# A change to a kernel

A Trainium2 kernel in Tile for eight cores. Each change is traced through the code before it is run; then its result is given, and at the end why.

## The inputs

From the reference program:

~~~python
D_MODEL = 2048
BATCH = 1
SEQ = 512
DEPTH = 1
CHUNK = 64
SSM_WIDTH = D_MODEL // 2
SSM_GROUP = 16
SSM_GROUPS = SSM_WIDTH // SSM_GROUP
SSM_STATE = 64
SSM_DT_MIN = 0.001
SSM_DT_MAX = 0.1
GDN_HEADS = 8
GDN_DK = 128
GDN_DV = 128
GDN_KDIM = GDN_HEADS * GDN_DK
GDN_VDIM = GDN_HEADS * GDN_DV
GDN_CONV_CH = 2 * GDN_KDIM + GDN_VDIM
CONV_WIDTH = 4
GDN_DT_MIN = 0.001
GDN_DT_MAX = 0.1
GDN_A_MAX = 16.0
FFN_HIDDEN = -(-8 * D_MODEL // (3 * 256)) * 256
IN_SIZES = (SSM_WIDTH, GDN_KDIM, GDN_KDIM, GDN_VDIM, GDN_VDIM, GDN_HEADS, GDN_HEADS, D_MODEL, D_MODEL)
PROJ_IN = sum(IN_SIZES)
DEEPNORM_ALPHA = (2 * DEPTH) ** 0.25
DEEPNORM_BETA = (8 * DEPTH) ** -0.25
LN_EPS = 1e-5
NORM_EPS = 1e-6
kernel_name = 'hybrid_s5_gdn_deepnorm_adaln'
_first_inputs = setup_float32
_narrow_inputs = setup_float32
~~~

The reference program's inputs, by name, type and shape, before any split over the cores:

~~~text
x: bfloat16 [1, 512, 2048]
c: bfloat16 [1, 2048]
w_ada: bfloat16 [1, 2048, 12288]
b_ada: bfloat16 [1, 12288]
w_in: bfloat16 [1, 2048, 9232]
ssm_lam_re: bfloat16 [1, 64, 64]
ssm_lam_im: bfloat16 [1, 64, 64]
ssm_log_dt: bfloat16 [1, 64]
ssm_b_re: bfloat16 [1, 64, 64, 16]
ssm_b_im: bfloat16 [1, 64, 64, 16]
ssm_c_re: bfloat16 [1, 64, 16, 64]
ssm_c_im: bfloat16 [1, 64, 16, 64]
ssm_d: bfloat16 [1, 1024]
ssm_w_glu: bfloat16 [1, 1024, 1024]
ssm_b_glu: bfloat16 [1, 1024]
gdn_conv_w: bfloat16 [1, 4, 3072]
gdn_a_log: bfloat16 [1, 8]
gdn_dt_bias: bfloat16 [1, 8]
gdn_norm_w: bfloat16 [1, 128]
w_up_ssm: bfloat16 [1, 1024, 2048]
w_up_gdn: bfloat16 [1, 1024, 2048]
w_mix_out: bfloat16 [1, 2048, 2048]
ln1_g: bfloat16 [1, 2048]
ln1_b: bfloat16 [1, 2048]
ffn_w_in: bfloat16 [1, 2048, 11264]
ffn_w_out: bfloat16 [1, 5632, 2048]
ln2_g: bfloat16 [1, 2048]
ln2_b: bfloat16 [1, 2048]
~~~

## The kernel

This version passes the check below. Parts that the changes do not touch are left out, as marked.

~~~python
import numpy as np
import ml_dtypes
import concourse.bass as bass
from concourse import mybir
from concourse.kernels.custom_comms.mesh import tile_mesh_einops_device
BF = mybir.dt.bfloat16
I32 = mybir.dt.int32
F32 = mybir.dt.float32
AF = mybir.ActivationFunctionType
OP = mybir.AluOpType
RG = [list(range(8))]
ALPHA = 2.0 ** 0.25
LN_EPS = 1e-5
def input_shard_spec():
    s8 = ("core_a", "core_b", "hbm")
    return {
        "ssm_lam_re": (None, s8, None), "ssm_lam_im": (None, s8, None), "ssm_log_dt": (None, s8),
        "ssm_b_re": (None, s8, None, None), "ssm_b_im": (None, s8, None, None),
        "ssm_c_re": (None, s8, None, None), "ssm_c_im": (None, s8, None, None),
        "ssm_d": (None, s8), "ssm_w_glu": (None, None, s8), "ssm_b_glu": (None, s8),
        "gdn_a_log": (None, s8), "gdn_dt_bias": (None, s8),
        "w_up_ssm": (None, None, s8), "w_up_gdn": (None, None, s8), "w_mix_out": (None, s8, None),
        "ffn_w_out": (None, s8, None),
    }
def _constants():
    i = np.arange(128)
    ident = np.eye(128)
    negm = np.where(i[None, :] >= i[:, None], 0.0, -1e30)
    levels = []
# ... lines 30 to 36 left out
    for r in range(8):
        for t in range(16):
            for a in range(2):
                for h in range(2):
                    sel[r * 16 + t, a, h, h * 32 + a * 16 + t] = 1.0
    cb = np.concatenate([ident, negm, swap, bd, sel.reshape(128, 256)] + levels, axis=1)
    U = (i[:, None] <= i[None, :]).astype(np.float32)
    gm = ((i[:, None] // 16) == np.arange(8)[None, :]).astype(np.float32)
# ... lines 45 to 54 left out
    mult = np.tile(np.concatenate([np.arange(64), np.arange(9)])[None, :], (128, 1))
    cf = np.concatenate([U, gm, sg1, -sg1, pair, dif, mult], axis=1).astype(np.float32)
    return cb.astype(ml_dtypes.bfloat16), cf
def kernel(tc, ins, outs):
    nc = tc.nc
    pid = nc.partition_id()
    V, A, G, T = nc.vector, nc.scalar, nc.gpsimd, nc.tensor
    out = outs[0]
    x_in = ins["x"][0]
    cb_np, cf_np = _constants()
    cb_d = nc.inline_tensor(cb_np, name="const_bf")
    cf_d = nc.inline_tensor(cf_np, name="const_f32")
    def act(o, i, f, bias=0.0, scale=1.0):
        return A.activation(o, i, f, bias=bias, scale=scale)
    def tt(o, a, b, op, eng=None):
        return (eng or V).tensor_tensor(out=o, in0=a, in1=b, op=op)
    def ts(o, a, s1, op0, s2=None, op1=None, eng=None):
        kw = {} if op1 is None else {"op1": op1}
        return (eng or V).tensor_scalar(out=o, in0=a, scalar1=s1, scalar2=s2, op0=op0, **kw)
    def stt(o, a, s, b, op0, op1):
        return V.scalar_tensor_tensor(out=o, in0=a, scalar=s, in1=b, op0=op0, op1=op1)
    def after(inst, first):
        tc.add_manual_dep(inst.ins, first.ins.name,
                          mybir.DependencyInfo(mybir.DependencyClass.Sync, mybir.DependencyReason.DATA), reason="order of loads")
    def follow(inst, first):
        tc.add_manual_dep(inst.ins, first.ins.name,
                          mybir.DependencyInfo(mybir.DependencyClass.NoSync, mybir.DependencyReason.DATA), reason="order of issue")
    with tc.sbuf_pool(name="cst", bufs=1) as cp, tc.sbuf_pool(name="one", bufs=1) as sp, \
            tc.sbuf_pool(name="k16", bufs=1) as p16, tc.sbuf_pool(name="k4", bufs=1) as p4, \
            tc.psum_pool(name="pbig", bufs=2) as pb, tc.psum_pool(name="pfill", bufs=2) as pf, \
            tc.psum_pool(name="psm", bufs=4) as pm:
        def big():
            return pb.tile([128, 512], F32, name="big")
        def fill():
            return pf.tile([128, 512], F32, name="fill")
        def sm(dt=F32):
            return pm.tile([128, 512 if dt == F32 else 1024], dt, name="sm" if dt == F32 else "smb", tag="sm")
        def S16(i, name):
            return p16.tile([128, 8192], BF, name=name, tag=f"s{i}")
        def S8(i, name):
            return p16.tile([128, 4096], BF, name=name, tag=f"s{i}")
        def S4(i, name):
            return p4.tile([128, 2048], BF, name=name, tag=f"q{i}")
        A.preload_act_table_set("natural_log_exp_and_others")
        xs = S4(0, "xs")[0:64, :]
        nc.sync.dma_start(out=xs, in_=x_in[bass.ds(pid * 64, 64), :])
        ada_src = ins["w_ada"][0].rearrange("(p k) (j x) -> p k j x", p=128, j=6)
        ada = [None] * 3
        def load_ada(q, slot):
            ada[q] = S16(slot, "ada")[:].rearrange("p (k x) -> p k x", k=16)
            return [nc.sync.dma_start(out=ada[q][:, :, j * 256:(j + 1) * 256],
                                      in_=ada_src[:, :, 2 * q + j, bass.ds(pid * 256, 256)]) for j in range(2)]
        c_t = sp.tile([128, 16], BF, name="c_t")
        idt = cp.tile([128, 128], BF, name="idt")
        nc.sync.dma_start(out=idt[:], in_=cb_d[:, 0:128])
        nc.sync.dma_start(out=c_t[:], in_=ins["c"][0].rearrange("(p k) -> p k", k=16))
        load_ada(0, 0)
        cb = cp.tile([128, cb_np.shape[1]], BF, name="cb")
        ident = idt[:]
        negm = cb[:, 128:256]
        swapm = cb[:, 256:384]
# ... lines 116 to 118 left out
        cf = cp.tile([128, cf_np.shape[1]], F32, name="cf")
        U = cf[:, 0:128]
# ... lines 121 to 126 left out
        rows = sp.tile([11, 384], BF, name="rows")
        V.memset(rows[:], 0.0)
        nc.sync.dma_start(out=rows[0:6, 0:256], in_=ins["b_ada"][0].rearrange("(j x) -> j x", j=6)[:, bass.ds(pid * 256, 256)])
        nc.sync.dma_start(out=rows[6:7, 0:128], in_=ins["gdn_norm_w"][0:1, :])
        nc.sync.dma_start(out=rows[6:7, 128:256], in_=ins["ssm_b_glu"][0:1, :])
        nc.sync.dma_start(out=rows[6:7, 256:384], in_=ins["ssm_d"][0:1, :])
        nc.sync.dma_start(out=rows[7:11, :].rearrange("k (s c) -> k s c", s=3),
                          in_=ins["gdn_conv_w"][0].rearrange("k (s x) -> k s x", s=3)[:, :, bass.ds(pid * 128, 128)])
        nc.sync.dma_start(out=cf[:], in_=cf_d[:, :])
        nc.sync.dma_start(out=cb[:], in_=cb_d[:, :])
        W = ins["w_in"][0].rearrange("(k p) c -> p k c", p=128)
        wqu = S16(4, "wqkvu")
        wqkv = wqu[:, 0:6144].rearrange("p (s k c) -> p s k c", s=3, k=16)
        wu = wqu[:, 6144:8192].rearrange("p (k c) -> p k c", k=16)
        alog = sp.tile([128, 2], BF, name="alog")
        ldt = sp.tile([128, 8], BF, name="ldt")
        lam8 = sp.tile([8, 2, 128], BF, name="lam8")
        b1 = sp.tile([128, 8, 16], BF, name="b1")
        cc1 = sp.tile([128, 128], BF, name="cc1")
        G.dma_start(out=ldt[:], in_=ins["ssm_log_dt"][0:1, :].to_broadcast([128, 8]))
        for s, nm in enumerate(("ssm_lam_re", "ssm_lam_im")):
            G.dma_start(out=lam8[:, s, 0:64], in_=ins[nm][0])
        G.dma_start(out=b1[0:64], in_=ins["ssm_b_re"][0].rearrange("g p h -> p g h"))
        G.dma_start(out=b1[64:128], in_=ins["ssm_b_im"][0].rearrange("g p h -> p g h"))
        G.dma_start(out=cc1[:, 0:64], in_=ins["ssm_c_re"][0].rearrange("g o p -> (g o) p"))
        G.dma_start(out=cc1[:, 64:128], in_=ins["ssm_c_im"][0].rearrange("g o p -> (g o) p"))
        G.dma_start(out=alog[:, 0:1], in_=ins["gdn_a_log"][0:1, :].to_broadcast([128, 1]))
        G.dma_start(out=alog[:, 1:2], in_=ins["gdn_dt_bias"][0:1, :].to_broadcast([128, 1]))
        epst = cp.tile([128, 5], F32, name="epst")
        V.memset(epst[:, 0:1], LN_EPS)
        V.memset(epst[:, 1:2], 1e-6)
        V.memset(epst[:, 2:3], 1.28e-10)
        V.memset(epst[:, 3:4], float(np.pi / 2))
        V.memset(epst[:, 4:5], LN_EPS / (ALPHA * ALPHA))
        onesb = cp.tile([128, 1], BF, name="onesb")
        V.memset(onesb[:], 1.0)
        c128 = cp.tile([128, 128], BF, name="c128")
        V.memset(c128[:], 1.0 / 128)
        c13 = cp.tile([128, 128], BF, name="c13")
        V.memset(c13[:], 2.0 ** -13)
        onesf = cp.tile([128, 128], F32, name="onesf")
        V.memset(onesf[:], 1.0)
        st = sp.tile([64, 4, 6], F32, name="st")
        for k in range(4):
            V.bn_stats(out=st[:, k, :], in_=xs[:, k * 512:(k + 1) * 512])
        mv = sp.tile([64, 2], F32, name="mv")
        V.bn_aggr(out=mv[:], in_=st[:].rearrange("p a b -> p (a b)"))
        rs1 = sp.tile([64, 1], F32, name="rs1")
        act(rs1[:], mv[:, 1:2], AF.Ln, bias=epst[0:64, 0:1])
        act(rs1[:], rs1[:], AF.Exp, scale=-0.5)
        xh = S4(1, "xh")[0:64, :]
        ts(xh, xs, mv[:, 0:1], OP.subtract, rs1[:], OP.mult)
        psx = sm(BF)
        for k in range(16):
            T.transpose(psx[:, k * 64:(k + 1) * 64], xh[:, k * 128:(k + 1) * 128], ident[0:64, 0:64])
        xT = sp.tile([128, 16, 64], BF, name="xT")
        first = V.tensor_copy(xT[:].rearrange("p a b -> p (a b)"), psx[:])
        xg = S16(3, "xg")[:].rearrange("p (r k t) -> p r k t", r=8, k=16)
        tile_mesh_einops_device(tc, xg, xT[:], repeat="R p k f -> S p R k f", replica_groups=RG)
        cs_f = sp.tile([128, 16], F32, name="cs_f")
        ts(cs_f[:], c_t[:], -1.0, OP.mult, 80.0, OP.min)
        act(cs_f[:], cs_f[:], AF.Exp)
        ts(cs_f[:], cs_f[:], 1.0, OP.add)
        V.reciprocal(cs_f[:], cs_f[:])
        cs = sp.tile([128, 16], BF, name="cs")
        tt(cs[:], cs_f[:], c_t[:], OP.mult)
        psr = sm(BF)
        for b in range(3):
            T.transpose(psr[:, b * 12:b * 12 + 11], rows[:, b * 128:(b + 1) * 128], ident[0:11, 0:11])
        cols = sp.tile([128, 3, 11], F32, name="cols")
        V.tensor_copy(cols[:], psr[:, 0:36].rearrange("p (b j) -> p b j", b=3)[:, :, 0:11])
        mods = sp.tile([128, 6, 2], F32, name="mods")
        def mod_part(q):
            pmod = fill()
            for j in range(2):
                for b in range(2):
                    o = j * 2 + b
                    for k in range(16):
                        T.matmul(pmod[:, o:o + 1], lhsT=ada[q][:, k, j * 256 + b * 128:j * 256 + (b + 1) * 128],
                                 rhs=cs[:, k:k + 1], start=(k == 0), stop=(k == 15))
            tt(mods[:, 2 * q:2 * q + 2, :], pmod[:, 0:4].rearrange("p (j b) -> p j b", j=2),
               cols[:, 0:2, 2 * q:2 * q + 2].rearrange("p b j -> p j b"), OP.add)
        mod_part(0)
        modg = sp.tile([128, 8, 4], F32, name="modg")
        tile_mesh_einops_device(tc, modg[:], mods[:, 0:2, :].rearrange("p j b -> p (j b)"),
                                repeat="R p f -> S p R f", replica_groups=RG)
        sc1 = sp.tile([128, 8, 2], F32, name="sc1")
        ts(sc1[:], modg[:, :, 2:4], 1.0, OP.add)
        h = S16(6, "h")[:].rearrange("p (k t) -> p k t", k=16)
        for k in range(16):
            r, b = k // 2, k % 2
            o = h[:, k, :].rearrange("p (r t) -> p r t", r=8)
            if k % 3 == 2:
                act(o, xg[:, :, k, :], AF.Identity, bias=modg[:, r, b:b + 1], scale=sc1[:, r, b:b + 1])
            else:
                h_last = ts(o, xg[:, :, k, :], sc1[:, r, b:b + 1], OP.mult, modg[:, r, b:b + 1], OP.add)
        prev = [first, first]
        def load(o, i, window=False):
            d = nc.sync.dma_start(out=o, in_=i)
            after(d, prev[-2] if window else first)
            if window:
                prev.append(d)
        wba16 = sp.tile([128, 16, 16], BF, name="wba16")
        load(wqkv[:, 1], W[:, :, bass.ds(pid * 128 + 2048, 128)])
        load(wba16[:], W[:, :, 5120:5136])
        load(wqkv[:, 0], W[:, :, bass.ds(pid * 128 + 1024, 128)])
        load(wqkv[:, 2], W[:, :, bass.ds(pid * 128 + 3072, 128)])
        with tc.sbuf_pool(name="k2", bufs=1) as p2, tc.sbuf_pool(name="k1", bufs=1) as p1:
            cnt = [0]
            def K2(name, dt=BF, tag=None):
                return p2.tile([128, 1024 if dt == BF else 512], dt, name=name, tag=tag or name)
            def K1(name, tag=None, bufs=1):
                return p1.tile([128, 512], BF, name=name, tag=tag or name, bufs=bufs)
            V.tensor_copy(lam8[:, :, 64:128], lam8[:, :, 0:64])
            pb2 = sm()
            T.matmul(pb2[:, 0:128], lhsT=swapm, rhs=b1[:].rearrange("p g h -> p (g h)"), start=True, stop=True)
            b2 = sp.tile([128, 8, 16], BF, name="b2")
            V.tensor_copy(b2[:].rearrange("p g h -> p (g h)"), pb2[:, 0:128])
            plam = sm(BF)
            for s in range(2):
                T.transpose(plam[:, s * 8:(s + 1) * 8], lam8[:, s, :], ident[0:8, 0:8])
            lam = sp.tile([128, 2, 8], F32, name="lam")
            V.tensor_copy(lam[:].rearrange("p a b -> p (a b)"), plam[:, 0:16])
            lr, li = lam[:, 0, :], lam[:, 1, :]
            def t8(nm, n=8):
                return sp.tile([128, n], F32, name=nm)
            dt = t8("dt")
            act(dt[:], ldt[:], AF.Exp)
            lrd, th, mag8 = t8("lrd"), t8("th"), t8("mag8")
            tt(lrd[:], lr, dt[:], OP.mult)
            tt(th[:], li, dt[:], OP.mult)
            kk = t8("kk")
            MAGIC = 12582912.0
            ts(kk[:], th[:], float(1 / (2 * np.pi)), OP.mult, MAGIC, OP.add)
# ... lines 261 to 286 left out
            def reduce(t, k):
                ts(k, t, float(1 / (2 * np.pi)), OP.mult, MAGIC, OP.add)
                ts(k, k, -MAGIC, OP.add)
                stt(t, k, -6.28125, t, OP.mult, OP.add)
                stt(t, k, -0.0019353071795864769, t, OP.mult, OP.add)
                ts(t, t, 3.1415925, OP.min, -3.1415925, OP.max)
# ... lines 293 to 301 left out
            ml = sp.tile([128, 8, 9], F32, name="ml")
# ... lines 303 to 311 left out
            ER, EI = sp.tile([128, 8, 64], F32, name="ER"), sp.tile([128, 8, 64], F32, name="EI")
# ... lines 313 to 315 left out
            PR = sp.tile([128, 8, 9], F32, name="PR")
            PI = sp.tile([128, 8, 9], F32, name="PI")
# ... lines 318 to 330 left out
            GR = sp.tile([128, 8, 8], F32, name="GR")
            GI = sp.tile([128, 8, 8], F32, name="GI")
# ... lines 333 to 342 left out
            pC = sm()
            T.matmul(pC[:, 0:128], lhsT=cc1[:], rhs=ident, start=True, stop=True)
            T.matmul(pC[:, 128:256], lhsT=cc1[:], rhs=swapm, start=True, stop=True)
            Cs = sp.tile([128, 2, 128], BF, name="Cs")
            ts(Cs[:].rearrange("p a b -> p (a b)"), pC[:, 0:256], sg1, OP.mult)
            Kbd = K2("Kbd")[:].rearrange("p (t m) -> p t m", t=8)
            for q in range(2):
# ... lines 350 to 353 left out
                tt(Kbd[:, 4 * q:4 * q + 4, :], pK[:].rearrange("p (t m) -> p t m", t=4),
                   bdm.unsqueeze(1).to_broadcast([128, 4, 128]), OP.mult)
            stt(Kbd[:, 0, :], ident, cols[:, 2, 6:7], Kbd[:, 0, :], OP.mult, OP.add)
            pW = sm(BF)
            for t in range(8):
                T.transpose(pW[:, t * 128:(t + 1) * 128], ext[:, t].rearrange("p g h -> p (g h)"), ident)
            WB = K2("WB")[:].rearrange("p (t m) -> p t m", t=8)
            A.copy(WB.rearrange("p a b -> p (a b)"), pW[:])
            WBm = S16(1, "WBm")[:].rearrange("p (g t m) -> p g t m", g=8, t=8)
            for g in range(8):
                if g % 2:
                    act(WBm[:, g], WB, AF.Copy, scale=gmask[:, g:g + 1])
                else:
                    ts(WBm[:, g], WB, gmask[:, g:g + 1], OP.mult)
            CAz = S16(2, "CAz")[:].rearrange("p (g t m) -> p g t m", g=8, t=8)
            G.memset(CAz, 0.0)
            pb_ = lambda t: t[:, :, 1:9].unsqueeze(3).to_broadcast([128, 8, 8, 16])
# ... lines 371 to 377 left out
            G.memset(m8t[:, :, 0:1], 0.0)
            load(wu, W[:, :, bass.ds(pid * 128, 128)])
            for i in load_ada(1, 3):
                after(i, first)
            wz = S4(0, "wz")[:].rearrange("p (k c) -> p k c", k=16)
            load(wz, W[:, :, bass.ds(pid * 128 + 4096, 128)])
            wum = S16(7, "wupmix")
            wup = wum[:, 0:4096].rearrange("p (s k c) -> p s k c", s=2, k=8)
            wmix = wum[:, 4096:8192].rearrange("p (k c) -> p k c", k=2)
            load(wup[:, 0], ins["w_up_ssm"][0].rearrange("(k p) c -> p k c", p=128))
            load(wup[:, 1], ins["w_up_gdn"][0].rearrange("(k p) c -> p k c", p=128))
            load(wmix, ins["w_mix_out"][0].rearrange("(k p) c -> p k c", p=128))
            wglu = sp.tile([128, 8, 128], BF, name="wglu")
            load(wglu[:], ins["ssm_w_glu"][0].rearrange("(k p) c -> p k c", p=128))
            wg = []
            for s in range(2):
                wg.append(S8(f"5{s}", "wg")[:].rearrange("p (k x) -> p k x", k=16))
                load(wg[s], W[:, :, bass.ds(pid * 256 + 5136 + 2048 * s, 256)])
            wba = sp.tile([128, 16, 2], BF, name="wba")
            V.tensor_copy(wba[:], wba16[:].rearrange("p k (s c) -> p k s c", s=2)[:, :, :, bass.ds(pid, 1)].rearrange("p k s c -> p k (s c)"))
            def proj(lhs, ps=big):
                p = ps()
                for k in range(16):
                    T.matmul(p[:], lhsT=lhs(k), rhs=h[:, k, :], start=(k == 0), stop=(k == 15))
                return p
            gd = S16(0, "gdn")
            dg = gd[:, 0:1536].rearrange("p (a b) -> p a b", a=12)
            pad = gd[:, 1536:1536 + 1548].rearrange("p (a b) -> p a b", a=3)
            MLT = gd[:, 3088:3088 + 3584].rearrange("p (l c d) -> p l c d", l=7, c=4)
            Z = gd[:, 6672:6672 + 1024].rearrange("p (c d) -> p c d", c=4)
            for s in range(3):
                for k in range(4):
                    col = cols[:, s, 7 + k:8 + k]
                    ts(dg[:, s * 4 + k, :], ident, col, OP.mult)
            V.memset(pad[:, :, 0:4], 0.0)
            qkvs = [K1("qs"), K1("ks"), K1("vs")]
            def conv(s):
                p = proj(lambda k: wqkv[:, s, k, :])
                A.copy(pad[:, s, 4:516], p[:])
                pc = big()
                for k in range(4):
                    T.matmul(pc[:], lhsT=dg[:, s * 4 + k, :], rhs=pad[:, s, k + 1:k + 513], start=(k == 0), stop=(k == 3))
                return act(qkvs[s][:], pc[:], AF.Silu)
# ... lines 421 to 426 left out
            ba = sp.tile([128, 4, 2], F32, name="ba")
# ... lines 428 to 434 left out
            for i in load_ada(2, 4):
                after(i, first)
            upin = S16(3, "upin")[:].rearrange("p (s r f) -> p s r f", s=2, r=8)
            ygg, ysg = upin[:, 1], upin[:, 0]
            uv = uT[:].rearrange("p (c j) -> p c j", j=8)
# ... lines 440 to 460 left out
            X = K1("X", "b")[:].rearrange("p (g c) -> p g c", g=8)
            tt(X.rearrange("p a b -> p (a b)"), x1_[:], x2_[:], OP.add)
            pYs = big()
            yv = pYs[:].rearrange("p (c i) -> p c i", i=8)
            T.matmul(pYs[:], lhsT=Kbd[:, 0, :], rhs=uT[:], start=True, stop=False)
            for t in range(1, 8):
                T.matmul(yv[:, :, t:8], lhsT=Kbd[:, t, :], rhs=uv[:, :, 0:8 - t], start=False, stop=False)
            for g in range(8):
                for i in range(8):
                    T.matmul(yv[:, 1:64, i], lhsT=CAz[:, g, i, :], rhs=X[:, g, 0:63], start=False, stop=(g == 7 and i == 7))
            zt = K1("zt", "c")
            act(zt[:], pYs[:], AF.Gelu_apprx_tanh)
            zg = S16(1, "zg")[:, 0:4096][:].rearrange("p (r f) -> p r f", r=8)
            tile_mesh_einops_device(tc, zg, zt[:], repeat="R p f -> S p R f", replica_groups=RG)
            pgl = big()
            for r in range(8):
                T.matmul(pgl[:], lhsT=wglu[:, r, :], rhs=zg[:, r, :], start=(r == 0), stop=(r == 7))
            hbg = sp.tile([128, 1], F32, name="hbg")
# ... lines 479 to 482 left out
            stt(ys[:], sgl[:], 1.0, zt[:], OP.add, OP.mult)
            tile_mesh_einops_device(tc, ysg, ys[:], repeat="R p f -> S p R f", replica_groups=RG)
            qs, ks, vs = qkvs[0][:], qkvs[1][:], qkvs[2][:]
            def t4(nm):
                return sp.tile([128, 4], F32, name=nm)
# ... lines 488 to 495 left out
            alf = sp.tile([128, 2], F32, name="alf")
            with tc.issue_after(h_last.ins):
                V.tensor_copy(alf[:], alog[:])
            xa, xb, gt = t4("xa"), t4("xb"), t4("gt")
# ... lines 500 to 504 left out
            nea = sp.tile([128, 1], F32, name="nea")
# ... lines 506 to 528 left out
            bcb = sp.tile([128, 4], BF, name="bcb")
            V.tensor_copy(bcb[:], bcol[:])
            eGb = sp.tile([128, 4], BF, name="eGb")
            V.tensor_copy(eGb[:], eG[:])
            prA = sm()
            for c in range(4):
                o = prA[:, c * 128:(c + 1) * 128]
                T.matmul(o, lhsT=gt[:, c:c + 1].to_broadcast([128, 128]), rhs=U, start=True, stop=False)
                T.matmul(o, lhsT=ident, rhs=negm, start=False, stop=True)
            dta = K1("dta")
            for c in range(4):
                act(dta[:, c * 128:(c + 1) * 128], prA[:, c * 128:(c + 1) * 128], AF.Exp, bias=cj[:, c:c + 1])
            pB = sm()
            for c in range(4):
                T.matmul(pB[:, c * 128:(c + 1) * 128], lhsT=bcb[:, c:c + 1].to_broadcast([128, 128]), rhs=ident, start=True, stop=True)
            kbT = K1("kbT")
            tt(kbT[:], ks, pB[:], OP.mult)
            pE = sm()
            for c in range(4):
                T.matmul(pE[:, c * 128:(c + 1) * 128], lhsT=eGb[:, c:c + 1].to_broadcast([128, 128]), rhs=ident, start=True, stop=True)
            qd = K1("qd")
            tt(qd[:], qs, pE[:], OP.mult)
# ... lines 551 to 554 left out
            MT = K1("MT")[:].rearrange("p (c d) -> p c d", c=4)
            tt(MT.rearrange("p a b -> p (a b)"), pKK[:], dta[:], OP.mult)
            TTm = [[None, None], [None, None]]
            def evac(g, o, p, add=None):
                if g:
                    A.copy(o, p)
                elif add is None:
                    V.tensor_copy(o, p)
                else:
                    tt(o, p, add, OP.add)
            for l in range(7):
                tt(MLT[:, l], MT, lvl[l].unsqueeze(1).to_broadcast([128, 4, 128]), OP.mult)
                if l == 0:
                    for g in range(2):
                        cur = K1("TTm", bufs=4)[:].rearrange("p (s c d) -> p s c d", s=2, c=2)
                        tt(cur[:, 0], MLT[:, 0, 2 * g:2 * g + 2], ident.unsqueeze(1).to_broadcast([128, 2, 128]), OP.add)
                        p0 = sm()
                        for c in range(2):
                            T.matmul(p0[:, c * 128:(c + 1) * 128], lhsT=cur[:, 0, c], rhs=ident, start=True, stop=True)
                        evac(g, cur[:, 1], p0[:, 0:256].rearrange("p (c d) -> p c d", c=2))
                        TTm[g] = cur
            for l in range(1, 7):
# ... lines 577 to 583 left out
                for g in range(2):
# ... lines 585 to 587 left out
                    for s_ in range(n):
                        for c in range(2):
                            o = pT[:, s_ * 256 + c * 128:s_ * 256 + (c + 1) * 128]
                            y = Ys[g][:, c * 128:(c + 1) * 128]
                            if g:
                                T.matmul(o, lhsT=ident, rhs=old[:, s_, c], start=True, stop=False)
                            if s_ == 0:
                                T.matmul(o, lhsT=y, rhs=old[:, 0, c], start=(g == 0), stop=True)
# ... lines 596 to 607 left out
            for c in range(4):
                s_ = slice(c * 128, (c + 1) * 128)
                T.transpose(pkt[:, s_], ks[:, s_], ident)
                T.transpose(pvt[:, s_], vs[:, s_], ident)
            kt = K1("kt", "sqk")[:].rearrange("p (c d) -> p c d", c=4)
            r4 = lambda p: p[:, 0:512].rearrange("p (c d) -> p c d", c=4)
# ... lines 614 to 630 left out
            for c in (1, 2):
                stt(AcT[:, c, :], ident, gtot[:, c:c + 1], pA[:, c * 128:(c + 1) * 128], OP.mult, OP.subtract)
            pQ = sm()
            for c in (1, 2, 3):
# ... lines 635 to 637 left out
            S = [None]
            pO = sm()
            for c in range(4):
                s_ = slice(c * 128, (c + 1) * 128)
                T.matmul(pO[:, s_], lhsT=u_(c), rhs=attT[:, s_], start=True, stop=(c == 0))
                if c > 0:
                    T.matmul(pO[:, s_], lhsT=S[c][:], rhs=Qt[:, s_], start=False, stop=True)
                if c < 3:
                    pS = sm()
                    T.matmul(pS[:, 0:128], lhsT=kt[:, c, :], rhs=u_(c), start=True, stop=(c == 0))
                    if c > 0:
                        T.matmul(pS[:, 0:128], lhsT=AcT[:, c, :], rhs=S[c][:], start=False, stop=True)
                    Sn = sp.tile([128, 128], BF, name=f"S{c}")
                    V.tensor_copy(Sn[:], pS[:, 0:128])
# ... lines 652 to 654 left out
            act(zs[:], pz[:], AF.Silu)
            ts(zs[:], zs[:], cols[:, 0, 6:7], OP.mult, 2.0, OP.mult)
            sqo = K1("sqo", "dta")
            act(sqo[:], pO[:], AF.Square)
            yo = K2("yo", F32)
            tt(yo[:], pO[:], zs[:], OP.mult)
            pN = sm()
            T.matmul(pN[:], lhsT=c128[:], rhs=sqo[:], start=True, stop=False)
            T.matmul(pN[:], lhsT=c13[:], rhs=sqq[:], start=False, stop=True)
            rso = K2("rso", F32, tag="uw")
            act(rso[:], pN[:], AF.Ln, bias=epst[:, 2:3])
            act(rso[:], rso[:], AF.Exp, scale=-0.5)
            yg = K1("yg", "qs")
            tt(yg[:], yo[:], rso[:], OP.mult)
            tile_mesh_einops_device(tc, ygg, yg[:], repeat="R p f -> S p R f", replica_groups=RG)
        gts = S4(4, "gts")[:].rearrange("p (x a b) -> p x a b", x=2, a=4)
        def gates(X):
            for s in range(2):
                for m in range(2):
                    p = fill()
                    for k in range(16):
                        T.matmul(p[:, 0:256], lhsT=wg[s][:, k, m * 128:(m + 1) * 128], rhs=h[:, k, X * 256:(X + 1) * 256],
                                 start=(k == 0), stop=(k == 15))
                    o = gts[:, X, s * 2 + m, :]
                    act(o, p[:, 0:256], AF.Tanh, scale=0.5)
        gates(0)
        mod_part(2)
        modf = sp.tile([128, 8, 8], F32, name="modf")
        tile_mesh_einops_device(tc, modf[:], mods[:, 2:6, :].rearrange("p j b -> p (j b)"),
                                repeat="R p f -> S p R f", replica_groups=RG)
        gmrow, gfrow = S4(2, "gmrow"), S4(3, "gfrow")
        gvb = sp.tile([128, 2, 16], BF, name="gvb")
        for s, (j, row) in enumerate(((0, gmrow), (3, gfrow))):
            ts(gvb[:, s, :].rearrange("p (r b) -> p r b", r=8), modf[:, :, 2 * j:2 * j + 2], (0.25, 1.0)[s] / ALPHA, OP.mult)
            for q in range(4):
                p = fill()
                for k in range(4):
                    T.matmul(p[:, k * 128:(k + 1) * 128], lhsT=gvb[:, s, 4 * q + k:4 * q + k + 1].to_broadcast([128, 128]), rhs=ident,
                             start=True, stop=True)
                A.copy(row[:, q * 512:(q + 1) * 512], p[:])
        for k in range(2):
            for n in range(4):
                s_ = slice(n * 512, (n + 1) * 512)
                tt(wmix[:, k, s_], wmix[:, k, s_], gmrow[:, s_], OP.mult, G)
        shf = sp.tile([128, 16], F32, name="shf")
        scf = sp.tile([128, 16], F32, name="scf")
        V.tensor_copy(shf[:].rearrange("p (r b) -> p r b", r=8), modf[:, :, 2:4])
        ts(scf[:].rearrange("p (r b) -> p r b", r=8), modf[:, :, 4:6], 1.0, OP.add)
        F = ins["ffn_w_in"][0].rearrange("(k p) c -> p k c", p=128)
        wf = [None] * 3
        wf[1] = S16(1, "wf")[:].rearrange("p (k c) -> p k c", k=16)
        wf[2] = S16(2, "wf")[:].rearrange("p (k c) -> p k c", k=16)
        wf[0] = S16(4, "wf")[:].rearrange("p (k c) -> p k c", k=16)
        for k in range(0, 16, 4):
            load(wf[1][:, k:k + 4], F[:, k:k + 4, bass.ds(pid * 704 + 5632, 512)], window=True)
        load(wf[2][:, :, 0:128], F[:, :, bass.ds(pid * 704 + 512, 128)], window=True)
        load(wf[2][:, :, 128:256], F[:, :, bass.ds(pid * 704 + 5632 + 512, 128)], window=True)
        load(wf[2][:, :, 256:320], F[:, :, bass.ds(pid * 704 + 640, 64)], window=True)
        load(wf[2][:, :, 320:384], F[:, :, bass.ds(pid * 704 + 5632 + 640, 64)], window=True)
        for k in range(0, 16, 4):
            load(wf[0][:, k:k + 4], F[:, k:k + 4, bass.ds(pid * 704, 512)], window=True)
        woa = S16(0, "woa")[:].rearrange("p (k c) -> p k c", k=4)
        for k in range(4):
            load(woa[:, k], ins["ffn_w_out"][0, k * 128:(k + 1) * 128, :], window=True)
        with tc.sbuf_pool(name="late", bufs=1, reuse_waits="tile") as lp:
            def LT(name, p, n, dt=BF, tag=None, bufs=1):
                return lp.tile([p, n], dt, name=name, tag=tag or name, bufs=bufs)
            xres = S4(1, "xres")[0:64, :].rearrange("p (x c) -> p x c", x=2)
            xsrc = x_in.rearrange("(x a p t) (h c) -> x h a p t c", x=2, a=2, p=8, h=2)
            for X in range(2):
                for hh in range(2):
                    for a in range(2):
                        load(xres[hh * 32 + a * 16:hh * 32 + (a + 1) * 16, X, :],
                             xsrc[X, hh, a, bass.ds(pid, 1)].rearrange("p t c -> (p t) c"))
            ln1 = LT("ln1", 64, 2048)[:].rearrange("p (a b) -> p a b", a=2)
            ln2 = S4(0, "ln2")[0:64, :].rearrange("p (a b) -> p a b", a=2)
            for lt, nms in ((ln1, ("ln1_g", "ln1_b")), (ln2, ("ln2_g", "ln2_b"))):
                for s, nm in enumerate(nms):
                    for hh in range(2):
                        load(lt[hh * 32:(hh + 1) * 32, s, :],
                             ins[nm][0:1, hh * 1024:(hh + 1) * 1024].to_broadcast([32, 1024]))
            def merge(X):
                s_ = slice(X * 256, (X + 1) * 256)
                mg = LT("mg", 128, 512, bufs=2)[:].rearrange("p (b f) -> p b f", b=2)
                for m in range(2):
                    pus = big()
                    for r in range(8):
                        T.matmul(pus[:, 0:256], lhsT=wup[:, 0, r, m * 128:(m + 1) * 128], rhs=ysg[:, r, s_], start=(r == 0), stop=(r == 7))
                    m1 = LT("m1", 128, 256, F32, bufs=2)
                    stt(m1[:], gts[:, X, m, :], 1.0, pus[:, 0:256], OP.add, OP.mult)
                    pug = fill()
                    for r in range(8):
                        T.matmul(pug[:, 0:256], lhsT=wup[:, 1, r, m * 128:(m + 1) * 128], rhs=ygg[:, r, s_], start=(r == 0), stop=(r == 7))
                    m2 = LT("m2", 128, 256, F32, bufs=2)
                    stt(m2[:], gts[:, X, 2 + m, :], 1.0, pug[:, 0:256], OP.add, OP.mult)
                    tt(mg[:, m, :], m1[:], m2[:], OP.add)
                return mg
            def exchange(lhs, rhs, kps, grow):
                part = LT("part", 128, 2048, bufs=2)
                land = LT("land", 128, 2048, bufs=2)
                for n in range(4):
                    p = (big, fill)[n % 2]()
                    for k, kp in enumerate(kps):
                        T.matmul(p[:], lhsT=lhs(k, kp), rhs=rhs(k, kp, slice(n * 512, (n + 1) * 512)),
                                 start=(k == 0), stop=(k == len(kps) - 1))
                    if grow is None:
                        A.copy(part[:, n * 512:(n + 1) * 512], p[:])
                    else:
                        tt(part[:, n * 512:(n + 1) * 512], p[:], grow[:, n * 512:(n + 1) * 512], OP.mult)
                tile_mesh_einops_device(tc, land[:], part[:], rearrange="R (S t) c -> S (R t) c", replica_groups=RG)
                return land
            def summed(lands, resid):
                ps = [sm(), sm()]
                for q in range(2):
                    T.matmul(ps[q][0:64, :], lhsT=ident[0:64, 0:64], rhs=resid[:, q * 512:(q + 1) * 512], start=True, stop=False)
                for a in range(2):
                    for q in range(2):
                        for hh in range(2):
                            T.matmul(ps[q][0:64, :], lhsT=selm[:, a, hh, :],
                                     rhs=lands[a][:, hh * 1024 + q * 512:hh * 1024 + (q + 1) * 512],
                                     start=False, stop=(a == 1 and hh == 1))
                return [p[0:64, :] for p in ps]
            def stats(srcs, eps):
                fst = LT("fst", 64, 12, F32, bufs=2)
                for q in range(2):
                    V.bn_stats(out=fst[:, q * 6:(q + 1) * 6], in_=srcs[q])
                fmv = LT("fmv", 64, 2, F32, bufs=2)
                V.bn_aggr(out=fmv[:], in_=fst[:])
                pp = sm()
                T.matmul(pp[0:64, 0:2], lhsT=pairm, rhs=fmv[:], start=True, stop=True)
                T.matmul(pp[0:64, 2:3], lhsT=difm, rhs=fmv[:, 0:1], start=True, stop=True)
                fm = LT("fm", 64, 8, F32, bufs=2)
                mu, y, w, x, xn = (fm[:, i:i + 1] for i in range(5))
                V.tensor_copy(fm[:, 5:8], pp[0:64, 0:3])
                stt(x, fm[:, 7:8], fm[:, 7:8], fm[:, 6:7], OP.mult, OP.add)
                ts(x, x, eps, OP.add)
                ts(w.bitcast(I32), x.bitcast(I32), 1, OP.logical_shift_right)
                ts(xn, x, -0.5, OP.mult)
                ts(y.bitcast(I32), w.bitcast(I32), -1.0, OP.mult, float(0x5f3759df), OP.add)
                for _ in range(3):
                    stt(w, y, xn, y, OP.mult, OP.mult)
                    stt(y, w, 1.5, y, OP.add, OP.mult)
                return fm[:, 5:6], y
            def norm_gain(srcs, o, st_, ln):
                mu, r = st_
                for q in range(2):
                    s_ = slice(q * 512, (q + 1) * 512)
                    xn = LT("xn", 64, 512, F32, bufs=2)
                    stt(xn[:], srcs[q], mu, ln[:, 0, s_], OP.subtract, OP.mult)
                    stt(o[:, s_], xn[:], r, ln[:, 1, s_], OP.mult, OP.add)
            x1 = [None, None]
            def mixer_out(X, mg):
                lands = [exchange(lambda k, kp: mg[:, k, a * 128:(a + 1) * 128], lambda k, kp, n: wmix[:, k, n], (128, 128), None)
                         for a in range(2)]
                ps = summed(lands, xres[:, X, :])
                x1[X] = LT("x1", 64, 1024, bufs=2)
                norm_gain(ps, x1[X], stats(ps, LN_EPS / (ALPHA * ALPHA)), ln1)
                mu, r = stats([x1[X][:, 0:512], x1[X][:, 512:1024]], LN_EPS)
                xh2 = LT("xh2", 64, 1024)
                ts(xh2[:], x1[X][:], mu, OP.subtract, r, OP.mult)
                pt = sm(BF)
                for k in range(8):
                    T.transpose(pt[:, k * 64:(k + 1) * 64], xh2[:, k * 128:(k + 1) * 128], ident[0:64, 0:64])
                pv = pt[:, 0:512].rearrange("p (k h t) -> p h k t", k=8, h=2)
                hs = LT("hs", 128, 512, bufs=2)
                hv = hs[:].rearrange("p (h k t) -> p h k t", h=2, k=8)
                for kc in range(16):
                    o, i = hv[:, kc // 8, kc % 8], pv[:, kc // 8, kc % 8]
                    if kc % 3 == 2:
# ... lines 824 to 826 left out
                h2g = S8(f"5{X}", "h2g")[:].rearrange("p (r f) -> p r f", r=8)
                tile_mesh_einops_device(tc, h2g, hs[:], repeat="R p f -> S p R f", replica_groups=RG)
                return h2g.rearrange("p r (k t) -> p k r t", k=16)
            mgA = merge(0)
# ... lines 831 to 833 left out
            h2B = mixer_out(1, mgB)
            wobh = S16(6, "wobh")
            wob = wobh[:, 0:4096].rearrange("p (k c) -> p k c", k=2)
            load(wob[:, 0, :], ins["ffn_w_out"][0, 512:640, :], window=True)
            load(wob[0:64, 1, :], ins["ffn_w_out"][0, 640:704, :], window=True)
            G.memset(wob[64:128, 1, :], 0.0)
            G.memset(wobh[64:128, 4096:4096 + 3072].rearrange("p (x k f) -> p x k f", x=2, k=6)[:, :, 5, :], 0.0)
            wo = [woa[:, k] for k in range(4)] + [wob[:, k] for k in range(2)]
            for X, h2 in ((0, h2A), (1, h2B)):
                hid = wobh[:, 4096 + X * 1536:4096 + (X + 1) * 1536].rearrange("p (k f) -> p k f", k=6)
                def ffn_in(wt, c0, ps=big):
                    p = ps()
                    for k in range(16):
                        T.matmul(p[:, 0:256], lhsT=wt[:, k, c0:c0 + 128], rhs=h2[:, k], start=(k == 0), stop=(k == 15))
                    return p
                rat = lambda t: t.rearrange("p (r a t) -> p r a t", r=8, a=2)
                art = lambda t: t.rearrange("p (a r t) -> p r a t", r=8, a=2)
                for m in range(5):
                    pg = ffn_in(wf[0], m * 128) if m < 4 else ffn_in(wf[2], 0)
                    sg = LT("m1", 128, 256, F32, bufs=2)
                    act(sg[:], pg[:, 0:256], AF.Silu)
                    pu2 = ffn_in(wf[1], m * 128, ps=fill) if m < 4 else ffn_in(wf[2], 128, ps=fill)
                    tt(art(hid[:, m, :]), rat(sg[:]), rat(pu2[:, 0:256]), OP.mult)
                pl = ffn_in(wf[2], 256)
                sg = LT("m1", 128, 256, F32, bufs=2)
                act(sg[0:64], pl[0:64, 0:256], AF.Silu)
                tt(art(hid[0:64, 5, :]), rat(sg[0:64]), rat(pl[64:128, 0:256]), OP.mult)
                lands = [exchange(lambda k, kp: hid[0:kp, k, a * 128:(a + 1) * 128], lambda k, kp, n: wo[k][0:kp, n], (128,) * 6, gfrow)
                         for a in range(2)]
                ps = summed(lands, x1[X])
                fob = LT("xh2", 64, 1024)
                norm_gain(ps, fob, stats(ps, LN_EPS / (ALPHA * ALPHA)), ln2)
                fin = S16((7, 1)[X], "fin")[0:64, :].rearrange("p (r c) -> p r c", r=8)
                tile_mesh_einops_device(tc, fin, fob[:], repeat="R p f -> S p R f", replica_groups=RG)
                od = out[0].rearrange("(x a r t) (h c) -> x h a t r c", x=2, a=2, r=8, h=2)
                for hh in range(2):
                    for a in range(2):
                        (nc.sync if hh else nc.scalar).dma_start(out=od[X, hh, a], in_=fin[hh * 32 + a * 16:hh * 32 + (a + 1) * 16, :, :])
~~~

## The check

Each version is built for the chip and then run in the instruction-level simulator with its race detector on. The run must end, and the outputs must be finite and agree with the reference within bounds. A version can fail by a data race, a semaphore race, a deadlock, NaN or inf, wrong values, a read of memory that it has not written, or a refusal by the build. The simulator fills memory that was never written with NaN and refuses most reads of bytes that still belong to an earlier tile. Tile gives a tile its slot at its first write; tiles of one tag take their slots in the order in which the code first writes them, while other ready work may be reordered; a deadlock over slots is found when the kernel is built. The race detector takes semaphore waits and drains, with what follows from them, as order. Queue order serves between TensorE's matmuls and transposes, except in the row-tile case below; on another engine it does not order a compute instruction's write after an earlier compute instruction's read, whatever the distance. It also counts as data races, when nothing orders them, two engines on one PSUM bank and 32-partition quadrant, reads included; two matmuls from different row tiles of one tiling mode into one bank and quadrant; and two Pool instructions in which different Q7 cores both read or both write the same 16 partitions, the cores being counted from each operand's start partition. A wait on an engine's compute instruction covers its earlier compute instructions. Most reads of SBUF or PSUM bytes last written under another tensor's name are refused, padding included.

## Change 1, to the kernel above

~~~diff
--- before.py
+++ after.py
@@ -179,10 +179,9 @@
         psx = sm(BF)
         for k in range(16):
             T.transpose(psx[:, k * 64:(k + 1) * 64], xh[:, k * 128:(k + 1) * 128], ident[0:64, 0:64])
-        xT = sp.tile([128, 16, 64], BF, name="xT")
-        first = V.tensor_copy(xT[:].rearrange("p a b -> p (a b)"), psx[:])
-        xg = S16(3, "xg")[:].rearrange("p (r k t) -> p r k t", r=8, k=16)
-        tile_mesh_einops_device(tc, xg, xT[:], repeat="R p k f -> S p R k f", replica_groups=RG)
+        xT = sp.tile([128, 1032], BF, name="xT")
+        V.tensor_copy(xT[:, 0:1024], psx[:])
+        xmod = xT[:, 1024:1032].bitcast(F32)
         cs_f = sp.tile([128, 16], F32, name="cs_f")
         ts(cs_f[:], c_t[:], -1.0, OP.mult, 80.0, OP.min)
         act(cs_f[:], cs_f[:], AF.Exp)
@@ -207,9 +206,11 @@
             tt(mods[:, 2 * q:2 * q + 2, :], pmod[:, 0:4].rearrange("p (j b) -> p j b", j=2),
                cols[:, 0:2, 2 * q:2 * q + 2].rearrange("p b j -> p j b"), OP.add)
         mod_part(0)
-        modg = sp.tile([128, 8, 4], F32, name="modg")
-        tile_mesh_einops_device(tc, modg[:], mods[:, 0:2, :].rearrange("p j b -> p (j b)"),
-                                repeat="R p f -> S p R f", replica_groups=RG)
+        first = V.tensor_copy(xmod, mods[:, 0:2, :].rearrange("p j b -> p (j b)"))
+        xga = p16.tile([128, 8256], BF, name="xg", tag="s3")[:].rearrange("p (r f) -> p r f", r=8)
+        tile_mesh_einops_device(tc, xga.bitcast(F32), xT[:].bitcast(F32), repeat="R p f -> S p R f", replica_groups=RG)
+        xg = xga[:, :, 0:1024].rearrange("p r (k t) -> p r k t", k=16)
+        modg = xga[:, :, 1024:1032].bitcast(F32)
         sc1 = sp.tile([128, 8, 2], F32, name="sc1")
         ts(sc1[:], modg[:, :, 2:4], 1.0, OP.add)
         h = S16(6, "h")[:].rearrange("p (k t) -> p k t", k=16)
@@ -700,22 +701,6 @@
         scf = sp.tile([128, 16], F32, name="scf")
         V.tensor_copy(shf[:].rearrange("p (r b) -> p r b", r=8), modf[:, :, 2:4])
         ts(scf[:].rearrange("p (r b) -> p r b", r=8), modf[:, :, 4:6], 1.0, OP.add)
-        F = ins["ffn_w_in"][0].rearrange("(k p) c -> p k c", p=128)
-        wf = [None] * 3
-        wf[1] = S16(1, "wf")[:].rearrange("p (k c) -> p k c", k=16)
-        wf[2] = S16(2, "wf")[:].rearrange("p (k c) -> p k c", k=16)
-        wf[0] = S16(4, "wf")[:].rearrange("p (k c) -> p k c", k=16)
-        for k in range(0, 16, 4):
-            load(wf[1][:, k:k + 4], F[:, k:k + 4, bass.ds(pid * 704 + 5632, 512)], window=True)
-        load(wf[2][:, :, 0:128], F[:, :, bass.ds(pid * 704 + 512, 128)], window=True)
-        load(wf[2][:, :, 128:256], F[:, :, bass.ds(pid * 704 + 5632 + 512, 128)], window=True)
-        load(wf[2][:, :, 256:320], F[:, :, bass.ds(pid * 704 + 640, 64)], window=True)
-        load(wf[2][:, :, 320:384], F[:, :, bass.ds(pid * 704 + 5632 + 640, 64)], window=True)
-        for k in range(0, 16, 4):
-            load(wf[0][:, k:k + 4], F[:, k:k + 4, bass.ds(pid * 704, 512)], window=True)
-        woa = S16(0, "woa")[:].rearrange("p (k c) -> p k c", k=4)
-        for k in range(4):
-            load(woa[:, k], ins["ffn_w_out"][0, k * 128:(k + 1) * 128, :], window=True)
         with tc.sbuf_pool(name="late", bufs=1, reuse_waits="tile") as lp:
             def LT(name, p, n, dt=BF, tag=None, bufs=1):
                 return lp.tile([p, n], dt, name=name, tag=tag or name, bufs=bufs)
@@ -733,6 +718,22 @@
                     for hh in range(2):
                         load(lt[hh * 32:(hh + 1) * 32, s, :],
                              ins[nm][0:1, hh * 1024:(hh + 1) * 1024].to_broadcast([32, 1024]))
+            F = ins["ffn_w_in"][0].rearrange("(k p) c -> p k c", p=128)
+            wf = [None] * 3
+            wf[1] = S16(1, "wf")[:].rearrange("p (k c) -> p k c", k=16)
+            wf[2] = S16(2, "wf")[:].rearrange("p (k c) -> p k c", k=16)
+            wf[0] = S16(4, "wf")[:].rearrange("p (k c) -> p k c", k=16)
+            for k in range(0, 16, 4):
+                load(wf[1][:, k:k + 4], F[:, k:k + 4, bass.ds(pid * 704 + 5632, 512)], window=True)
+            load(wf[2][:, :, 0:128], F[:, :, bass.ds(pid * 704 + 512, 128)], window=True)
+            load(wf[2][:, :, 128:256], F[:, :, bass.ds(pid * 704 + 5632 + 512, 128)], window=True)
+            load(wf[2][:, :, 256:320], F[:, :, bass.ds(pid * 704 + 640, 64)], window=True)
+            load(wf[2][:, :, 320:384], F[:, :, bass.ds(pid * 704 + 5632 + 640, 64)], window=True)
+            for k in range(0, 16, 4):
+                load(wf[0][:, k:k + 4], F[:, k:k + 4, bass.ds(pid * 704, 512)], window=True)
+            woa = S16(0, "woa")[:].rearrange("p (k c) -> p k c", k=4)
+            for k in range(4):
+                load(woa[:, k], ins["ffn_w_out"][0, k * 128:(k + 1) * 128, :], window=True)
             def merge(X):
                 s_ = slice(X * 256, (X + 1) * 256)
                 mg = LT("mg", 128, 512, bufs=2)[:].rearrange("p (b f) -> p b f", b=2)
@@ -765,14 +766,14 @@
                 return land
             def summed(lands, resid):
                 ps = [sm(), sm()]
-                for q in range(2):
-                    T.matmul(ps[q][0:64, :], lhsT=ident[0:64, 0:64], rhs=resid[:, q * 512:(q + 1) * 512], start=True, stop=False)
                 for a in range(2):
                     for q in range(2):
                         for hh in range(2):
                             T.matmul(ps[q][0:64, :], lhsT=selm[:, a, hh, :],
                                      rhs=lands[a][:, hh * 1024 + q * 512:hh * 1024 + (q + 1) * 512],
-                                     start=False, stop=(a == 1 and hh == 1))
+                                     start=(a == 0 and hh == 0), stop=False)
+                for q in range(2):
+                    T.matmul(ps[q][0:64, :], lhsT=ident[0:64, 0:64], rhs=resid[:, q * 512:(q + 1) * 512], start=False, stop=True)
                 return [p[0:64, :] for p in ps]
             def stats(srcs, eps):
                 fst = LT("fst", 64, 12, F32, bufs=2)
~~~

### Trace

1. Hunks in order.
 - Hunk 1: `xT` becomes `[128, 1032]` BF, with `xmod` an F32 view of columns 1024:1032. The first gather goes, and the copy from `psx` no longer defines `first`.
 - Hunk 2: `first` becomes the copy of `mods[:, 0:2, :]` into `xmod`. One F32 gather fills `xga` (tag `s3`, 8256 BF); `xg` and `modg` become views of it. Tile `modg` goes.
 - Hunks 3 and 4: the loads of `wf` and `woa` move inside pool `late`, behind the `xres`, `ln1` and `ln2` loads.
 - Hunk 5: in `summed` the residual matmul moves from first to last in each group, and the start and stop flags move with it.

2. Shapes of the merged gather. `xT[:].bitcast(F32)` is 128 x 516. `xga` has 8256 / 8 = 1032 BF per row, so its F32 view is 128 x 8 x 516. The pattern `"R p f -> S p R f"` takes [128, 516] to [128, 8, 516], the form the old `modg` gather used with f = 4. Row r starts at byte 2064r: 0 for r=0, 8256 for r=4, 14448 for r=7; each divides by 4. The last row ends at 14448 + 2064 = 16512 = 8256 x 2, so the tile is filled exactly.

3. Do the views name the right bytes? `xga[:, :, 0:1024]` splits into k=16, t=64, so element (r, k, t) is at 1032r + 64k + t. The sender wrote `xT[:, 0:1024]` from `psx[:, k * 64:(k + 1) * 64]`, the same k, t order. `modg` is BF 1024:1032, bytes 2048 to 2063 of the row, or four F32. The sender wrote `mods[:, 0:2, :].rearrange("p j b -> p (j b)")`, again (j b). So `modg[:, :, 2:4]` is still j=1, the scale, and `modg[:, r, b:b+1]` is the shift. F32 scalar and bias pointers remain F32 and 4-byte aligned, as the Trainium skill's operand alignment rule asks.

4. Are all bytes of `xT` written before the gather? `V.tensor_copy(xT[:, 0:1024], psx[:])` covers 0:1024; `first` writes 1024:1032 through `xmod`. Both are writes to tile `xT`, and the gather reads the whole tile, so Tile makes it wait for both. `mods[:, 0:2, :]` is written by `mod_part(0)` with q=0, rows 0:2. Bit patterns: two finite bf16 values seen as one F32 remain finite because the upper half supplies the exponent, and the move is only a copy. No NaN arises.

5. Could moving `first` close a cycle? The loads gated by it are `wqkv`, `wba16`, `wu`, `load_ada(1, 3)` and the rest. `mod_part(0)` needs `ada[0]` from `load_ada(0, 0)`, `cs` from `c_t`, `cols` from `rows`, and `idt`. Those loads are issued earlier and never call `after`. Thus `first` depends on no load it gates. Every use of the name (`prev = [first, first]`, `load`, the `after(i, first)` lines) follows the new definition.

6. Slot `s3`. The first tile is `xga`, then `ada` from `load_ada(1, 3)`, then `upin`. With `modg` inside `xga`, the release waits for `sc1` and all sixteen `h` instructions, which already read `xg`. Trips k=0, k=8 and k=15 read `xg[:, :, k, :]` at step 1032 over r and write `h` (8 x 64). `load_ada(1, 3)` waits for these; none needs `ada[1]`. No printed line reads `modg` after the `h` loop; the left-out lines are not judged.

7. Space: `s3` grows from 16384 to 16512 bytes, `xT` from 2048 to 2064, and `modg` gives back 128. Net growth is 16 bytes before padding. The total cannot be formed because pools and tiles are partly left out; growth is tiny.

8. The moved loads: which waits change? `wf[1]` waits for `zg` in `s1`, `wf[2]` for `CAz` in `s2`, `wf[0]` for `ada` in `s4`, `woa` for `gd` in `s0`. `xres` waits for the earlier owner of `q1`, `ln2` for `wz` in `q0`, and `ln1` for the users of its own bytes under pool `late`. Can a load now ahead on the SP queue wait for one behind it? `xres`, `ln1` and `ln2` wait on readers traced earlier, none of which uses `wf` or `woa`. All the waits point back, so the queue drains. No tag changes its order of first writes: the moved tiles use s0, s1, s2, s4, the passed ones q0, q1 and late tags.

9. The window chain. `prev` starts as two entries of `first`; the window loads run in the same sequence, the first two waiting for `first`, the third for the first load, and so on. The `xres` and `ln` loads do not append. `wob` continues the chain afterwards. Names `F`, `wf`, `woa` are set before `ffn_in` and `wo` use them.

10. `summed`, flags by hand. For q=0: (a=0, hh=0) start=True; (0,1), (1,0), (1,1) start=False; then the residual with start=False, stop=True. q=1 is the same on the other tile. Could the second start clear the first group's bits? `ps[0]` and `ps[1]` are full 2 KiB tiles, hence separate banks; the Trainium skill gives the clear as one bank by the quadrants written. All five matmuls write rows 0:64 and all 512 columns, so each later one adds. The sum has the same five terms.

11. Row tiles in `summed`: `selm` has K=128, the residual K=64 at partition 0. Are these two row tiles of one tiling mode? No: K=128 occupies the whole array height, and only one 64-row tile is used per bank, so no second tile of the same mode meets it. TensorE writes land in issue order by the Trainium skill. The readers in `stats` and `norm_gain` wait for the residual matmul.

12. PSUM slots: tag `sm` has four. Both tiles are now first written after the lands arrive, in the order `ps[0]`, `ps[1]`; then `pp`, then `pt`. At most the two sums and one more are held at once, so no slot cycle. `resid` (`xres` or `x1[X]`) is read later but stays live; for the FFN, `x1` has two buffers and is not rewritten.

13. Weighing: no certain fault and no possible race was found. The riskiest new access is the strided F32 view `xga[:, :, 1024:1032].bitcast(F32)`; `tile_mesh_einops_device(tc, xga.bitcast(F32), xT[:].bitcast(F32), ...)` writes every byte of it in matching layout. Residual doubt lies with width-changing bitcasts and the small space growth. The forecast is a pass.

Verdict before the run: it passes the check (chance of passing: 83 in 100).

### Result

The version passed the check.

## Why change 1 passed

A near version produced NaN or inf:

~~~text
concourse.bass_interp.WorkerFailure: Worker process crashed during simulation: 5 (exit code 1), 7 (exit code 1), 8 (exit code 1)
Worker 5 raised bass_rust.NonfiniteError: xT_201 has 1 nan elements, 0.0007570251937984497%
(The other workers' errors are in this exception's `raised`, and on stderr.)
~~~

From that version to this one:

~~~diff
--- before.py
+++ after.py
@@ -209,5 +209,5 @@
         first = V.tensor_copy(xmod, mods[:, 0:2, :].rearrange("p j b -> p (j b)"))
         xga = p16.tile([128, 8256], BF, name="xg", tag="s3")[:].rearrange("p (r f) -> p r f", r=8)
-        tile_mesh_einops_device(tc, xga, xT[:], repeat="R p f -> S p R f", replica_groups=RG)
+        tile_mesh_einops_device(tc, xga.bitcast(F32), xT[:].bitcast(F32), repeat="R p f -> S p R f", replica_groups=RG)
         xg = xga[:, :, 0:1024].rearrange("p r (k t) -> p r k t", k=16)
         modg = xga[:, :, 1024:1032].bitcast(F32)
~~~

The riskiest place is the dtype under which the merged buffer crosses the cores. `xT` is declared BF, but its last eight columns hold four fp32 values, written through `xmod = xT[:, 1024:1032].bitcast(F32)`. Read as bf16, each fp32 is two elements, and the low half is arbitrary mantissa bits; if bits 7 to 14 of it are all ones, the element reads as NaN or inf though the fp32 is finite.

The near version sent `xga, xT[:]` as BF. Its message, `xT_201 has 1 nan elements, 0.0007570251937984497%`, fits: 128 x 1032 = 132096 elements, and one of them is that percentage. The message does not name the element, but the passing run does: that line is the only difference. A NaN in columns 0:1024 would still reach `h`, and one in an upper half would make the fp32 itself NaN, yet the F32 form gives finite outputs. So the element is a low half of a modulation value.

`tile_mesh_einops_device(tc, xga.bitcast(F32), xT[:].bitcast(F32), ...)` closes it. Each fp32 modulation value is then checked whole. Each pair of normalized bf16 values becomes one fp32 whose exponent comes from the upper bf16, so finite pairs stay finite. Later reads use the right widths: `xg` as BF over 0:1024, `modg` as F32 over 1024:1032. That the buffer is tested for NaN in the dtype of the transfer's access pattern is inferred from the message's percentage, which counts bf16 elements, and from the pass of the F32 form. It is a simulator check; no run on the chip is shown.

The trace in hindsight. Step 4 decided it: "the upper half supplies the exponent" closes the NaN risk for the F32 view, though it never says why a BF view would fail. Step 8's "none of which uses `wf` or `woa`" rests partly on left-out lines of the mixer phase. Step 12's "at most the two sums and one more" is not shown. Even if the `pt` of one `mixer_out` is counted beside the two sums and the `pp` of the next pass, that is four tiles for four slots, and the readers of `pt` need none of the later ones, so its conclusion stands. Step 11 gives K=128 for `selm` from an unprinted slice; the unpacking of `sel` supports it. No other step is in doubt. The pass settles, for the simulator, step 7's space and step 13's doubt about the bitcasts.

To carry over. When fp32 values are packed into a bf16 buffer, check the dtype under which every transfer reads the whole buffer: a low half of a finite fp32 can read as a bf16 NaN, while pairs of finite bf16 values viewed as fp32 stay finite.
